# A change to a kernel

A Trainium2 kernel in raw Bass. Each change is traced through the code before it is run; then its result is given, and at the end why.

## The inputs

From the reference program:

~~~python
D_MODEL = 1024
BATCH = 1
SEQ = 256
DEPTH = 2
HEAD_DIM = 64
N_RET = 6
N_NSA = 6
N_KV = 2
HPG = N_NSA // N_KV
N_GM = 4
GM_DIM = 64
RET_W = N_RET * HEAD_DIM
NSA_W = N_NSA * HEAD_DIM
GM_W = N_GM * GM_DIM
MIX_W = RET_W + NSA_W + GM_W
RET_CHUNK = 128
CMP_LEN = 32
CMP_STRIDE = 16
SEL_BLOCK = 64
N_SEL = 16
WINDOW = 512
Q_BLOCK = 128
GM_CHUNK = 128
N_BUCKETS = 32
MAX_DISTANCE = 128
ROPE_THETA = 10000.0
D_FF = -(-8 * D_MODEL // (3 * 256)) * 256
SPLIT_SIZES = (RET_W, RET_W, RET_W, RET_W, NSA_W, 3 * 2 * N_KV * HEAD_DIM, 3 * N_NSA, 2 * GM_W)
IN_W = sum(SPLIT_SIZES)
EPS = 1e-6
BIG = 1e9
NEG = -1e30
N_EVEN = (DEPTH + 1) // 2
N_ODD = DEPTH // 2
HGRN_DIM = D_MODEL // 2
HGRN_HEAD_DIM = 128
HGRN_HEADS = HGRN_DIM // HGRN_HEAD_DIM
HGRN_CHUNK = 64
S5_DIM = D_MODEL - HGRN_DIM
S5_GROUP = 16
S5_GROUPS = S5_DIM // S5_GROUP
S5_STATE = 64
S5_DT_MIN = 1e-3
S5_DT_MAX = 1e-1
EVEN_IN = 4 * HGRN_DIM + S5_DIM
MLA_HEADS = 8
MLA_Q_RANK = 384
MLA_KV_RANK = 256
CONV_W = 3
def setup_inputs(seed=0):
    out = dict(first_inputs(seed))
    for name, value in second_inputs(seed + 1).items():
        if name != "x":
            out[name + "_2"] = value
    return out
def setup_inputs(seed=0):
    import zlib
    import numpy as np
    out = dict(_drawn_inputs(seed))
    spreads = {}
    factors = {'nsa_q_gain': 8.0,
     'nsa_k_gain': 8.0,
     'gm_b': 5.1,
     'norm_mix_g_2': 3.899,
     'norm_ffn_g_2': 3.883,
     'final_norm_g_2': 8.285,
     'hgrn_norm_g_2': 8.0,
     's5_a_re_2': 64.0,
     's5_a_im_2': 47.624,
     's5_log_dt_2': 50.2,
     's5_b_re_2': 64.0,
     's5_b_im_2': 64.0,
     's5_c_re_2': 64.0,
     's5_c_im_2': 64.0,
     's5_b_glu_2': 25.153,
     'mla_q_norm_g_2': 8.0,
     'mla_kv_norm_g_2': 8.0,
     'ffn_conv_b_2': 5.701}
    for name, (base, spread) in spreads.items():
        noise = np.random.default_rng([zlib.crc32(name.encode()), seed]).standard_normal(out[name].shape)
        drawn = base * np.exp(spread * noise) if base else spread * noise
        out[name] = __import__('jax').numpy.asarray(drawn.astype(out[name].dtype))
    for name, factor in factors.items():
        out[name] = (out[name] * factor).astype(out[name].dtype)
    return out
~~~

## The kernel

This version passes the check below. Parts that the changes do not touch are left out, as marked.

~~~python
from contextlib import ExitStack
import numpy as np
import concourse.bass as bass
from concourse import mybir
F32 = mybir.dt.float32
F32R = mybir.dt.float32r
I32 = mybir.dt.int32
ALU = mybir.AluOpType
ACT = mybir.ActivationFunctionType
AX_X = mybir.AxisListType.X
P = 128
T = 256
NT = T // P
D = 1024
KC = D // P
DEPTH = 2
HD = 64
NH = 6
HPG = 3
RET_W = NH * HD
IN_W = 3218
O_RQ, O_RK, O_RV, O_RG = 0, RET_W, 2 * RET_W, 3 * RET_W
O_NQ = 4 * RET_W
O_KV = O_NQ + RET_W
O_NG = O_KV + 768
O_GM = O_NG + 18
GM_W = 256
NCMP = 15
CMP_LEN, CMP_STRIDE = 32, 16
# ... lines 30 to 34 left out
COLS = 512
# ... lines 36 to 40 left out
HC = 64
# ... lines 42 to 53 left out
def shape_constants():
    f = np.float32
    p = np.arange(P)
    ident = np.eye(P, dtype=f)
# ... lines 58 to 69 left out
    decay = dec[:, :P, :].transpose(1, 0, 2).astype(f)
# ... lines 71 to 89 left out
        self.own, self.others = {}, {}
    def made(self, sem):
        self.own[sem.name] = self.own.get(sem.name, 0) + 1
        return self.own[sem.name]
    def next(self, sem, n=1):
        self.others[sem.name] = self.others.get(sem.name, 0) + n
        return self.others[sem.name]
# ... lines 97 to 99 left out
    def turn(self):
        return self.free[self.n % len(self.free)], self.n // len(self.free)
    def fill(self, name):
        self.at[name] = self.n
        self.n += 1
        return self.bank(name)
    def bank(self, name):
        return self.t[:, self.at[name] % len(self.full), :]
    def fills(self, name):
        return self.full[self.at[name] % len(self.full)], 1
    def filled(self, name):
        return self.full[self.at[name] % len(self.full)], self.at[name] // len(self.full) + 1
    def frees(self, name):
        return self.free[self.at[name] % len(self.free)], 1
    def freed(self, name):
        return self.free[self.at[name] % len(self.free)], self.at[name] // len(self.free) + 1
class Weights:
# ... lines 117 to 123 left out
    def load(self, name):
        slot = len(self.pieces) % len(self.landed)
        self.count[slot] += 16 * len(self.manifest[name][1])
        self.pieces.append([name, slot, self.count[slot], None])
        return self.landed[slot], self.count[slot]
    def plain(self):
        name, slot = self.pieces[-1][:2]
        return self.raw[:, slot, 0:self.size(name)]
    def release(self, sem, value):
        self.pieces[-1][3] = (sem, value)
# ... lines 134 to 152 left out
def build(nc, a, out):
    ctx = ExitStack()
    with ctx:
# ... lines 156 to 161 left out
        rows = sb("rows", [P, NT, D])
        hTh = sb("hTh", [P, KC, T], F32R)
        hTl = sb("hTl", [P, KC, T], F32R)
        NRAW, NPAIR, PIECE = 3, 3, 2048
        wraw = sb("wraw", [P, NRAW, PIECE])
        wpair = sb("wpair", [P, NPAIR, 2, PIECE], F32R)
        ident = sb("ident", [P, P])
# ... lines 169 to 182 left out
        ss = sb("ss", [P, 64])
        rs = sb("rs", [P, 64])
# ... lines 185 to 191 left out
        arena = sb("arena", [P, ARENA])
# ... lines 193 to 201 left out
        proj = c1("p (t n) -> p t n", NT * IN_W, t=NT)
        decay = c1("p (h n) -> p h n", NH * T, h=NH)
        bias = c1("p (h n) -> p h n", NH * 3 * P, h=NH)
        peT = c1("p (j k) -> p j k", 2 * DEPTH * CMP_LEN, rows=HD, j=2 * DEPTH)
        gains = c1("p (l k d) -> p l k d", DEPTH * 4 * HD, l=DEPTH, k=4)
        gmws = c1("p (l g n) -> p l g n", DEPTH * 4 * P, l=DEPTH, g=4)
        cw2 = c1("p (j n) -> p j n", DEPTH * 2 * HD, rows=HD, j=2 * DEPTH)
        qk = c1(None, 6 * T)
        qTr, kTr = (qk[:, k * 3 * T:(k + 1) * 3 * T].rearrange("p (b n) -> p b n", b=3) for k in range(2))
        probs = [qk[:, 0:512], qk[:, 512:1024], proj[:, 0, 0:512], proj[:, 1, 0:512]]
# ... lines 212 to 214 left out
        blocks = c1(None, 2 * CMP_LEN * 30)
        blk = blocks[0:HD].rearrange("p (j l n) -> p j l n", j=2, l=CMP_LEN)
        pcT = blocks[0:16, 0:NT * NH * P].rearrange("p (q n) -> p q n", q=NT * NH)
        onehot, line = blocks[0:NBUCKET + 1, 0:LINE], blocks[0:NH, LINE:2 * LINE]
        aT = proj[0:HD, :, 0:512].rearrange("p j (g n) -> p j g n", g=2)
        turned = c1(None, 1536)
        sT = turned.rearrange("p (b n) -> p b n", b=4)
        pT = turned.rearrange("p (b n) -> p b n", b=3)
        qn = c1("p (t n) -> p t n", NT * RET_W, t=NT)
        kn = c1("p (t n) -> p t n", NT * 256, t=NT)
        wsT = c1("p (g n) -> p g n", 4 * P, g=4)
        vn = c1("p (t n) -> p t n", NT * GM_W, t=NT)
        h1 = c1("p (j n) -> p j n", 2 * 30, rows=HD, j=2)
        kc = c1(None, 256, rows=16)
        kcn = c1(None, P, rows=16)
        s_c = c1("p (q n) -> p q n", NT * NH * NCMP, q=NT * NH)
# ... lines 231 to 241 stand in the diff
        sinT = c2("p (i n) -> p i n", ST * T, i=ST)
        eg = c2("p (t n) -> p t n", NT * 1024, t=NT)
        qTe = c2("p (h n) -> p h n", HG * T, h=HG)
        lf = c2("p (h n) -> p h n", HG * T, h=HG)
        key = c2("p (h n) -> p h n", HG * T, h=HG)
# ... lines 247 to 294 left out
        acc = Banks(accum, [sem(f"acc_full{i}") for i in range(4)], [sem(f"acc_free{i}") for i in range(4)])
        wk = Banks(work, [sem(f"work_full{i}") for i in range(4)], [sem(f"work_free{i}") for i in range(4)])
# ... lines 297 to 299 left out
        def panel(name, w, k, cols):
            c0, c1_ = cols
# ... lines 302 to 315 left out
        IN_COLS = [(c, min(c + COLS, IN_W)) for c in range(0, IN_W, COLS)]
# ... lines 317 to 357 left out
        S = {n: sem(n) for n in names}
        W = Weights(wraw, wpair, [sem(f"raw_in{i}") for i in range(NRAW)], S["w_low"], man)
# ... lines 360 to 363 left out
        def vec(at, n, src, slot=0):
# ... lines 365 to 397 left out
        def _(pe):
            ln, own = Counts(), S["pe_chain"]
            mm = nc.tensor.matmul
            tr = nc.tensor.transpose
# ... lines 402 to 421 left out
            def rows_by(name, width):
                b = []
                for t in range(NT):
                    pe.wait_ge(*acc.turn())
                    b.append(acc.fill(name + (t,)))
                per = min(KC, PIECE // width)
                for u in range(KC // per):
                    pe.wait_ge(*W.parts((name, u)))
                    w = [m.rearrange("p (c n) -> p c n", c=per) for m in W.pair()]
                    for t in range(NT):
                        for k in range(per):
                            c = u * per + k
                            i = mm3(b[t][:, 0:width], hT_at(c, slice(t * P, (t + 1) * P)), [m[:, k, :] for m in w], c == 0, c == KC - 1)
                        if u == KC // per - 1:
                            i.then_inc(*acc.fills(name + (t,)))
                    if u < KC // per - 1:
                        piece_used(i)
                    else:
                        W.used(*acc.filled(name + (NT - 1,)))
# ... lines 441 to 454 left out
            def ffn(n, tag):
# ... lines 456 to 460 left out
                def gate_up(f):
                    pe.wait_ge(*wk.turn())
                    b = wk.fill(("gu", tag, f))
                    pe.wait_ge(*W.parts(("gu", tag, f)))
# ... lines 465 to 470 left out
                def down(s):
                    pe.wait_ge(*W.parts(("dn", tag, s)))
                    w = [m.rearrange("p (c n) -> p c n", c=FSTEP) for m in W.pair()]
                    pe.wait_ge(S["hid_ready"], ln.next(S["hid_ready"], FSTEP))
                    for t in range(NT):
                        x_ = slice(t * P, (t + 1) * P)
# ... lines 477 to 483 left out
                    if s < NSTEP - 1:
                        i.then_inc(S["down_done"], 1)
                        W.used(S["down_done"], (NSTEP - 1) * tag + s + 1)
                    else:
                        W.used(*acc.filled(("y", tag, 3)))
# ... lines 489 to 497 left out
            for k, n in enumerate((NVEC, 88, 88)):
                pe.wait_ge(*wk.turn())
                b = wk.fill(("vec", k))
                tr(b[:, 0:n], vraw[0:n, k, :], ident[0:n, 0:n]).then_inc(*wk.fills(("vec", k)))
            pe.wait_ge(*wk.turn())
            b = wk.fill(("pe",))
            tr(b[0:HD, 0:P], peraw, ident[:]).then_inc(*wk.fills(("pe",)))
            pe.wait_ge(*wk.turn())
            b = wk.fill(("line",))
# ... lines 507 to 514 stand in the diff
                        pe.wait_ge(*wk.turn())
                        b = wk.fill(("rT", l, t, k))
                        for q in range(3):
# ... lines 518 to 523 stand in the diff
                    o.append(acc.fill(("ro", l, t)))
                def ret_out(h):
                    pe.wait_ge(*wk.freed(("rs", l, h)))
                    s = sT[:, h % 4, :]
                    e = slice(h * HD, (h + 1) * HD)
                    v = [proj[:, t, O_RV + h * HD:O_RV + (h + 1) * HD] for t in range(NT)]
                    i = mm(o[0][:, e], s[:, 0:P], v[0], start=True, stop=True)
                    if h == NH - 1:
                        i.then_inc(*acc.fills(("ro", l, 0)))
                    mm(o[1][:, e], s[:, P:2 * P], v[0], start=True, stop=False)
                    i = mm(o[1][:, e], s[:, 2 * P:3 * P], v[1], start=False, stop=True)
                    if h == NH - 1:
# ... lines 536 to 551 stand in the diff
                    for g in range(2):
                        for t in range(NT):
# ... lines 554 to 559 stand in the diff
                    b = wk.fill(("nqT", l, t))
                    for q in range(3):
                        i = tr(b[:, q * P:(q + 1) * P], qn[:, t, q * P:(q + 1) * P], ident[:])
                    i.then_inc(*wk.fills(("nqT", l, t)))
                pe.wait_ge(*wk.turn())
                b = wk.fill(("nkT", l))
                for br in range(2):
                    for t in range(NT):
                        i = tr(b[:, (br * NT + t) * P:(br * NT + t + 1) * P], kn[:, t, br * P:(br + 1) * P], ident[:])
                i.then_inc(*wk.fills(("nkT", l)))
                pe.wait_ge(*wk.turn())
                b = wk.fill(("wsT", l))
# ... lines 572 to 587 stand in the diff
                for j in range(2):
                    for g in range(2):
                        c = (j * 2 + g) * HD
                        i = mm(b[0:NCMP, c:c + HD], h1[:, j, g * NCMP:(g + 1) * NCMP], cw2[:, 2 * l + j, :], start=True, stop=True)
                i.then_inc(*wk.fills(("kc", l)))
# ... lines 593 to 595 left out
                for g in range(4):
                    i = mm(b[:, g * P:(g + 1) * P].rearrange("p (t n) -> p t n", t=NT), wsT[:, g, :],
                           vn[:, :, g * HD:(g + 1) * HD], start=True, stop=True)
# ... lines 599 to 602 left out
                tr(b[:, 0:NCMP], kcn[0:NCMP, :], ident[0:NCMP, 0:NCMP]).then_inc(*wk.fills(("kcT", l)))
                pe.wait_ge(*wk.freed(("nkT", l)))
                pe.wait_ge(*wk.freed(("kcT", l)))
                for g in range(2):
                    pe.wait_ge(*wk.turn())
                    b = wk.fill(("sc", l, g))
                    r = slice(HD * g, HD * g + HD)
                    for t in range(NT):
                        for q in range(HPG):
                            c = (t * HPG + q) * 16
                            i = mm(b[:, c:c + NCMP], qTn[r, q, t * P:(t + 1) * P], kTc[r, 0:NCMP], start=True, stop=True)
# ... lines 614 to 616 left out
                def score(n):
                    t, h = steps[n]
                    g, q = h // HPG, h % HPG
                    r = slice(HD * g, HD * g + HD)
# ... lines 621 to 695 left out
            for g in (1, 0, 2, 3, 4):
# ... lines 697 to 699 left out
                for q in range(2):
                    pe.wait_ge(*acc.turn())
                    b = acc.fill(("even", g, q))
                    pe.wait_ge(*W.parts((("even", g), q)))
# ... lines 704 to 738 left out
            for n in range(NCH):
# ... lines 740 to 742 left out
                for h in range(HG):
                    dst = o[t][po:po + HC, h * P:(h + 1) * P]
# ... lines 745 to 856 left out
            for n in range(len(steps) + LAG + 1):
                if n < len(steps):
# ... lines 859 to 864 left out
                    mm(b[:, 0:K], qrT[r, h // 2, t * P:(t + 1) * P], krT[r, 0:K], start=False, stop=True).then_inc(*wk.fills(("ms", n)))
# ... lines 866 to 894 left out
        def _(act):
            ln, own = Counts(), S["act_chain"]
            fn = nc.scalar.activation
            def norm():
                for t in range(NT):
                    act.wait_ge(S["x_ready"], ln.next(S["x_ready"]))
                    fn(rows[:, t, :], x[:, t, :], ACT.Square, accum_out=ss[:, t:t + 1]).then_inc(S["norm_sums"], 1)
            highs = [0]
            def split_high(n):
                for k in range(highs[0], min(highs[0] + n, len(W.split))):
                    act.wait_ge(*W.loaded(k))
                    if k >= NPAIR:
                        act.wait_ge(*W.emptied(k))
                    fn(W.pair(k)[0], W.source(k), ACT.Copy).then_inc(S["w_high"], 1)
                    highs[0] = k + 1
            def hT_high(n, t, q):
                act.wait_ge(*wk.freed(("T", n, t, q)))
                fn(hTh[:, 4 * q:4 * q + 4, t * P:(t + 1) * P], stage[:, q, :].rearrange("p (k n) -> p k n", k=4), ACT.Copy).then_inc(S["hT_high"], 1)
# ... lines 913 to 917 left out
            def mixed_high(l):
                for t in range(NT):
                    for q in range(2):
                        act.wait_ge(*wk.filled(("T", ("mixed", l), t, q)))
                        b = wk.bank(("T", ("mixed", l), t, q)).rearrange("p (k n) -> p k n", k=4)
                        fn(hTh[:, 4 * q:4 * q + 4, t * P:(t + 1) * P], b, ACT.Copy).then_inc(S["hT_high"], 1)
# ... lines 924 to 938 left out
            def ffn(n, tag):
                normed_high(n)
                v = vecs[:, tag - 1, :] if tag >= 2 else None
                for s in range(NSTEP):
# ... lines 943 to 946 left out
                    for f in chunks:
# ... lines 948 to 951 left out
                        if tag < 2:
                            fn(sg[:, f % 4, :], b[:, 0:T], ACT.Silu).then_inc(S["act_silu"], 1)
                        else:
                            fn(sg[:, f % 4, :], b[:, 0:T], ACT.Identity, scale=v[:, 44 + f:45 + f], bias=v[:, 66 + f:67 + f]).then_inc(S["conv_in"], 1)
                    if tag >= 2:
                        for f in chunks:
                            act.wait_ge(S["conv_done"], ln.next(S["conv_done"]))
                            fn(sg[:, f % 4, :], sg[:, f % 4, :], ACT.Silu).then_inc(S["act_silu"], 1)
                    split_high(1)
                    for f in chunks:
# ... lines 962 to 964 left out
                        fn(hidh[:, f % 4, :], sg[:, f % 4, :], ACT.Copy).then_inc(S["hid_high"], 1)
                    if s:
                        split_high(1)
            act.dma_start(ident[:], a["const_ident"]).then_inc(S["ident_in"], 16)
            for dst, src in P1:
                act.dma_start(dst, src, allow_slow_non_contiguous=True).then_inc(S["params_in"], 16)
            for dst, src in TABLES:
                act.dma_start(dst, src, allow_slow_non_contiguous=True).then_inc(S["tables_in"], 16)
# ... lines 973 to 976 left out
            fn(line, b[0:NH, :], ACT.Copy).then_inc(*wk.frees(("line",)))
# ... lines 978 to 982 left out
            for l in range(DEPTH):
# ... lines 984 to 986 left out
                if l == 0:
                    act.wait_ge(S["line_out"], 16)
                    for h in range(NH):
                        act.dma_start(bias[:, h, :], bass.AP(bias_line, h * P * LINE + P - 1, [[LINE - 1, P], [1, 3 * P]])).then_inc(S["bias_in"], 16)
                for g, (c0, c1_) in enumerate(IN_COLS):
                    if g < 5:
                        split_high(1)
                    for t in range(NT):
                        act.wait_ge(*acc.filled(("in", l, g, t)))
                        b = acc.bank(("in", l, g, t))
# ... lines 997 to 1017 stand in the diff
                    fn(qTn[:, :, t * P:(t + 1) * P], b[:, 0:384].rearrange("p (b n) -> p b n", b=3), ACT.Copy).then_inc(*wk.frees(("nqT", l, t)))
# ... lines 1019 to 1028 stand in the diff
                def exps(n):
                    t, h = n // NH, n % NH
                    K = P * (t + 1)
                    act.wait_ge(S["scores_ready"], ln.next(S["scores_ready"]))
                    for br in range(2):
# ... lines 1034 to 1036 left out
                def probsT(n):
# ... lines 1038 to 1046 left out
                    fn(pT[:, n % 3, 0:w], b[:, 0:w], ACT.Copy).then_inc(*wk.frees(("pT", l, n)))
                for n in range(NT * NH + LAG):
                    if n < NT * NH:
                        exps(n)
                    if n == 0:
                        for k in range(3):
                            act.wait_ge(*wk.filled(("pcT", l, k)))
                            b = wk.bank(("pcT", l, k))
                            fn(pcT[0:NCMP, 4 * k:4 * k + 4, :], b[0:NCMP, :].rearrange("p (q n) -> p q n", q=4), ACT.Copy).then_inc(*wk.frees(("pcT", l, k)))
# ... lines 1056 to 1061 left out
                if l == DEPTH - 1:
                    act.wait_ge(S["mixed"], ln.next(S["mixed"], DEPTH))
                    for dst, src in P2:
                        act.dma_start(dst, src, allow_slow_non_contiguous=True).then_inc(S["s5_params_in"], 16)
# ... lines 1066 to 1069 left out
            for g in (1, 0, 2, 3, 4):
                if g < 4:
                    split_high(1)
                for q in range(2):
# ... lines 1074 to 1077 left out
                    elif g in (0, 4):
                        dst = qTe if g == 0 else uT
                        fn(dst[:, 2 * q:2 * q + 2, :].rearrange("p h n -> p (h n)"), b, ACT.Copy).then_inc(*acc.frees(("even", g, q)))
                    else:
                        fn(eg[:, q, (g - 2) * 512:(g - 1) * 512], b, ACT.Copy).then_inc(*acc.frees(("even", g, q)))
# ... lines 1083 to 1096 left out
            for t in range(NT):
                act.wait_ge(*wk.filled(("kkT", t)))
                b = wk.bank(("kkT", t))
                fn(kk[:, t].rearrange("p h n -> p (h n)"), b, ACT.Copy).then_inc(*wk.frees(("kkT", t)))
            act.wait_ge(*acc.freed(("even", 3, 1)))
            fn(eg[:, :, 512:1024], eg[:, :, 512:1024], ACT.Silu).then_inc(S["silu_ready"], 1)
            act.wait_ge(S["silu_ready"], ln.made(S["silu_ready"]))
            for t in range(NT):
                act.wait_ge(*wk.freed(("eT", t)))
                fn(hTh[:, 0:4, t * P:(t + 1) * P], stage[:, t, :].rearrange("p (k n) -> p k n", k=4), ACT.Copy).then_inc(S["hT_high"], 1)
            for q in range(4):
                act.wait_ge(*acc.freed(("sy", q)))
                fn(zT[:, q, :], uT[:, q, :], ACT.Gelu_apprx_tanh).then_inc(S["s5_z"], 1)
# ... lines 1110 to 1123 left out
            for q in range(2):
                act.wait_ge(S["z_gated"], ln.next(S["z_gated"]))
                fn(hTh[:, 4 + 2 * q:6 + 2 * q, :], zT[:, 2 * q:2 * q + 2, :], ACT.Copy, scale=0.5).then_inc(S["hT_high"], 1)
# ... lines 1127 to 1139 left out
            for g, (c0, c1_) in enumerate(ODD_COLS):
                for t in range(NT):
                    act.wait_ge(*acc.filled(("odd", g, t)))
                    b = acc.bank(("odd", g, t))
                    fn(oin[:, t, c0:c1_], b[:, 0:c1_ - c0], ACT.Copy).then_inc(*acc.frees(("odd", g, t)))
            for q in range(4):
                act.wait_ge(*acc.filled(("qn", q)))
                b = acc.bank(("qn", q))
                fn(qnT[:, 2 * q:2 * q + 2, :].rearrange("p h n -> p (h n)"), b, ACT.Copy).then_inc(*acc.frees(("qn", q)))
                act.wait_ge(*acc.filled(("qr", q)))
                b = acc.bank(("qr", q))
                fn(qr[:, :, q * P:(q + 1) * P], b[:, 0:T].rearrange("p (t n) -> p t n", t=NT), ACT.Copy).then_inc(*acc.frees(("qr", q)))
            for g in range(2):
                for q in range(2 * g, 2 * g + 2):
                    act.wait_ge(*acc.filled(("kn", q)))
                    b = acc.bank(("kn", q))
                    fn(knT[:, 2 * q:2 * q + 2, :].rearrange("p h n -> p (h n)"), b, ACT.Copy).then_inc(*acc.frees(("kn", q)))
                for t in range(NT):
                    act.wait_ge(*acc.filled(("v", t, g)))
                    b = acc.bank(("v", t, g))
                    fn(vt[:, t, g * 512:(g + 1) * 512], b, ACT.Copy).then_inc(*acc.frees(("v", t, g)))
            for t in range(NT):
                act.wait_ge(*wk.filled(("qrT", t)))
                b = wk.bank(("qrT", t))
                fn(qrT[:, :, t * P:(t + 1) * P], b.rearrange("p (b n) -> p b n", b=4), ACT.Copy).then_inc(*wk.frees(("qrT", t)))
# ... lines 1165 to 1194 left out
        def _(pool):
# ... lines 1196 to 1217 left out
            def s5_tables():
# ... lines 1219 to 1280 left out
                for r, (f1, f2, op) in enumerate(((cr, ci, ALU.subtract), (ci, cr, ALU.add))):
# ... lines 1282 to 1285 left out
                    for g in range(2):
                        p_ = slice(64 * g, 64 * g + 64)
                        to = S["s5_pad"] if r and g else own
# ... lines 1289 to 1295 left out
                while n < T:
# ... lines 1297 to 1307 left out
                    to = S["table_done"] if 2 * n == T else own
# ... lines 1309 to 1350 left out
        def _(dve):
# ... lines 1352 to 1354 left out
            def over(ap, n):
                return ap.unsqueeze(len(ap.shape)).to_broadcast(list(ap.shape) + [n])
# ... lines 1357 to 1360 left out
            def split_low(n):
                for k in range(lows[0], min(lows[0] + n, len(W.split))):
                    dve.wait_ge(S["w_high"], k + 1)
                    hi, lo = W.pair(k)
                    tt(lo, W.source(k), hi, ALU.subtract).then_inc(S["w_low"], 1)
                    lows[0] = k + 1
            def into_hT(n, gain):
# ... lines 1368 to 1371 left out
                for t in range(NT):
                    for q in range(2):
# ... lines 1374 to 1378 left out
                        tt(stage[:, q, :].rearrange("p (k n) -> p k n", k=4), b, over(vecs[:, 0, gain + 4 * q:gain + 4 * q + 4], P), ALU.mult).then_inc(*wk.frees(("T", n, t, q)))
# ... lines 1380 to 1444 left out
            def combine(l, t):
# ... lines 1446 to 1450 left out
                dst = rows[:, t, RET_W:2 * RET_W].rearrange("p (h d) -> p h d", d=HD)
                for br in range(3):
# ... lines 1453 to 1455 left out
                    tt(o, b, over(gate[:, t, :, br], HD), ALU.mult).then_inc(*acc.frees(("no", l, t, br)))
                    dve.wait_ge(*acc.freed(("no", l, t, br)))
                    if br:
                        to = S["mixed"] if t and br == 2 else own
                        tt(dst, dst, o, ALU.add).then_inc(to, 1)
                        dve.wait_ge(to, ln.made(to))
            dve.wait_ge(S["x_in"], 16)
            dve.sem_inc(S["x_ready"], NT)
            for k, n in enumerate((NVEC, 88, 88)):
# ... lines 1465 to 1470 left out
            v.tensor_copy(peT[:].rearrange("p j k -> p (j k)"), b[0:HD, 0:P]).then_inc(*wk.frees(("pe",)))
# ... lines 1472 to 1485 left out
            dve.wait_ge(own, ln.made(own))
            ts(lbt[:, 12:16], lbt[:, 8:12], -0.5, 0.5, ALU.mult, ALU.add).then_inc(own, 1)
            dve.wait_ge(own, ln.made(own))
            tt(lbt[:, 8:12], lbt[:, 8:12], lbt[:, 12:16], ALU.add).then_inc(own, 1)
            dve.wait_ge(own, ln.made(own))
# ... lines 1491 to 1503 stand in the diff
                sq = nsq.rearrange("p (t n) -> p t n", t=NT)
                tt(sq, q3, q3, ALU.mult).then_inc(own, 1)
                dve.wait_ge(own, ln.made(own))
                ssv = ss[:, 4:24].rearrange("p (t n) -> p t n", t=NT)
                v.tensor_reduce(ss[:, 4:16].rearrange("p (t h) -> p t h", t=NT), sq.rearrange("p t (h d) -> p t h d", d=HD), AX_X, ALU.add).then_inc(own, 1)
                dve.wait_ge(own, ln.made(own))
                sk4 = sk.rearrange("p (t b n) -> p t b n", t=NT, b=2)
                for t in range(NT):
# ... lines 1512 to 1517 stand in the diff
                    qv = qn[:, t, :].rearrange("p (q g d) -> p g q d", q=HPG, g=2)
                    src = proj[:, t, O_NQ:O_KV].rearrange("p (g q d) -> p g q d", q=HPG, g=2)
                    tt(qv, src, over(rs[:, 4 + t * NH:4 + (t + 1) * NH].rearrange("p (g q) -> p g q", g=2), HD), ALU.mult).then_inc(own, 1)
                    dve.wait_ge(own, ln.made(own))
                    stt(qn[:, t, :].rearrange("p (h d) -> p h d", d=HD), qn[:, t, :].rearrange("p (h d) -> p h d", d=HD), HD ** -0.5,
                                across(gains[:, l, 0, :], 1, NH), ALU.mult, ALU.mult).then_inc(own, 1)
                    dve.wait_ge(own, ln.made(own))
                    kv_ = kn[:, t, :].rearrange("p (b g d) -> p b g d", b=2, g=2)
                    tt(kv_, k4[:, t].rearrange("p b (g d) -> p b g d", g=2),
                               over(rs[:, 16 + 4 * t:20 + 4 * t].rearrange("p (b g) -> p b g", b=2), HD), ALU.mult).then_inc(own, 1)
                    dve.wait_ge(own, ln.made(own))
# ... lines 1529 to 1555 stand in the diff
                               over(rs[:, 24 + 4 * t:28 + 4 * t], HD), ALU.mult).then_inc(own, 1)
                    dve.wait_ge(own, ln.made(own))
                dve.wait_ge(*wk.filled(("wsT", l)))
                b = wk.bank(("wsT", l)).rearrange("p (g n) -> p g n", g=4)
# ... lines 1560 to 1575 stand in the diff
                dve.wait_ge(*wk.freed(("kc", l)))
                tt(kcn[0:NCMP, :], kc[0:NCMP, 0:P], kc[0:NCMP, 0:P], ALU.mult).then_inc(own, 1)
                dve.wait_ge(own, ln.made(own))
                v.tensor_reduce(ss[0:NCMP, 32:34], kcn[0:NCMP, :].rearrange("p (g d) -> p g d", g=2), AX_X, ALU.add).then_inc(S["head_sums"], 1)
                dve.wait_ge(S["head_sums"], ln.made(S["head_sums"]))
                dve.wait_ge(S["head_scale"], ln.next(S["head_scale"], 2))
                kc3 = kcn[0:NCMP, :].rearrange("p (g d) -> p g d", g=2)
                tt(kc3, kc[0:NCMP, 0:P].rearrange("p (g d) -> p g d", g=2), over(rs[0:NCMP, 32:34], HD), ALU.mult).then_inc(own, 1)
                dve.wait_ge(own, ln.made(own))
                tt(kc3, kc3, across(gains[0:NCMP, l, 1, :], 1, 2), ALU.mult).then_inc(S["kc_rows"], 1)
# ... lines 1586 to 1588 left out
                v.tensor_copy(kTc[:, 0:NCMP], b[:, 0:NCMP]).then_inc(*wk.frees(("kcT", l)))
                if l == 0:
                    dve.wait_ge(S["bias_in"], 16 * NH)
                for g in range(2):
                    dve.wait_ge(*wk.filled(("sc", l, g)))
                    b = wk.bank(("sc", l, g))[:, 0:NT * HPG * 16].rearrange("p (q n) -> p q n", n=16)
                    for t in range(NT):
                        at = (1 - t) * P + CMP_LEN - 1
                        i = tt(s_c[:, t * NH + g * HPG:t * NH + (g + 1) * HPG], b[:, t * HPG:(t + 1) * HPG, 0:NCMP],
                               bias[:, g * HPG:(g + 1) * HPG, at:at + 14 * CMP_STRIDE + 1:CMP_STRIDE], ALU.add)
# ... lines 1599 to 1604 left out
                v.tensor_reduce(nmax[:, 8:20], s_c, AX_X, ALU.max).then_inc(own, 1)
                dve.wait_ge(own, ln.made(own))
                tt(s_c, s_c, over(nmax[:, 8:20], NCMP), ALU.subtract).then_inc(S["cmp_scores"], 1)
                dve.wait_ge(S["cmp_scores"], ln.made(S["cmp_scores"]))
                dve.wait_ge(S["cmp_exp"], ln.next(S["cmp_exp"]))
                v.tensor_reduce(lsum[:, :, :, 0], s_c, AX_X, ALU.add).then_inc(own, 1)
# ... lines 1611 to 1614 left out
                for n in range(NT * NH):
# ... lines 1616 to 1624 left out
                    v.tensor_reduce(nmax[:, 2 * (n % 4):2 * (n % 4) + 2], s, AX_X, ALU.max, negate=True).then_inc(S["scores_ready"], 1)
                    if n == 1:
                        dve.wait_ge(*acc.filled(("gm", l)))
                        g_ = acc.bank(("gm", l)).rearrange("p (g t n) -> p g t n", g=4, t=NT)
                        for g in range(4):
                            dst = rows[:, :, 2 * RET_W + g * HD:2 * RET_W + (g + 1) * HD]
# ... lines 1631 to 1637 left out
                    if n == 2:
                        dve.wait_ge(S["silu_ready"], ln.next(S["silu_ready"]))
                        for t_ in range(NT):
                            r3 = ro[:, t_, :].rearrange("p (h d) -> p h d", d=HD)
                            tt(r3, r3, over(rs[:, 36 + NH * t_:36 + NH * (t_ + 1)], HD), ALU.mult).then_inc(own, 1)
                            dve.wait_ge(own, ln.made(own))
                        tt(ro, ro, proj[:, :, O_RG:O_NQ], ALU.mult).then_inc(own, 1)
                        dve.wait_ge(own, ln.made(own))
                    if n == 3:
                        dve.wait_ge(S["gates_ready"], ln.next(S["gates_ready"]))
# ... lines 1648 to 1658 left out
            for r in range(2):
                for key_, dst in (("bbT", bbT), ("cT", cT)):
# ... lines 1661 to 1665 left out
                    v.tensor_copy(dst[:, r].rearrange("p i n -> p (i n)"), b).then_inc(*wk.frees((key_, r)))
# ... lines 1667 to 1689 left out
            tt(chunks(lf), over(chunks(bcum)[:, :, HC - 1], HC), chunks(bcum), ALU.subtract).then_inc(S["hg_cum"], 1)
# ... lines 1691 to 1735 left out
            v.tensor_reduce(ss[:, 4:12], kk.rearrange("p t h n -> p (t h) n"), AX_X, ALU.add).then_inc(S["head_sums"], 1)
# ... lines 1737 to 1821 left out
            v.tensor_reduce(ss[:, 4:6], osq[:, :, 0:MQ], AX_X, ALU.add).then_inc(S["head_sums"], 1)
            dve.wait_ge(S["head_sums"], ln.made(S["head_sums"]))
            v.tensor_reduce(ss[:, 6:8], osq[:, :, MQ:MQ + MKV], AX_X, ALU.add).then_inc(S["head_sums"], 1)
# ... lines 1825 to 1832 left out
            for t in range(NT):
                ts(oin[:, t, 0:MQ], oin[:, t, 0:MQ], rs[:, 4 + t:5 + t], None, ALU.mult).then_inc(own, 1)
                dve.wait_ge(own, ln.made(own))
                to = S["odd_rows"] if t else own
# ... lines 1837 to 1925 left out
~~~

## The check

Each version is built for the chip and then run in the instruction-level simulator with its race detector on. The run must end, and the outputs must be finite and agree with the reference within bounds. A version can fail by a data race, a semaphore race, a deadlock, NaN or inf, wrong values, a read of memory that it has not written, or a refusal by the build. The simulator fills memory that was never written with NaN and refuses most reads of bytes that still belong to an earlier tile. The race detector takes semaphore waits and drains, with what follows from them, as order. Queue order serves between TensorE's matmuls and transposes, except in the row-tile case below; on another engine it does not order a compute instruction's write after an earlier compute instruction's read, whatever the distance. It also counts as data races, when nothing orders them, two engines on one PSUM bank and 32-partition quadrant, reads included; two matmuls from different row tiles of one tiling mode into one bank and quadrant; and two Pool instructions in which different Q7 cores both read or both write the same 16 partitions, the cores being counted from each operand's start partition. A wait on an engine's compute instruction covers its earlier compute instructions. Most reads of SBUF or PSUM bytes last written under another tensor's name are refused, padding included.

## Change 1, to the kernel above

~~~diff
--- before.py
+++ after.py
@@ -231,11 +231,12 @@
         nmax = c1(None, 32)
         lsum = c1("p (t h b) -> p t h b", 36, t=NT, h=NH)
         gate = c1("p (t h b) -> p t h b", 36, t=NT, h=NH)
-        rsq = osum = qn
+        osum = qn
+        rsq = rows[:, :, RET_W:2 * RET_W]
         free_rows = rows[:].rearrange("p t n -> p (t n)")
         rtmp = [free_rows[:, 0:768], free_rows[:, 768:1536], qk[:, 0:768], qk[:, 768:1536]]
-        nsq = free_rows[:, 0:768]
-        sk = free_rows[:, 1536:2048]
+        nsq = qn.rearrange("p t n -> p (t n)")
+        sk = vn.rearrange("p t n -> p (t n)")
         vraw = qn.rearrange("p t n -> p (t n)")[:, 0:3 * P].rearrange("p (k n) -> p k n", k=3)
         c2 = Carve()
         cosT = c2("p (i n) -> p i n", ST * T, i=ST)
@@ -507,8 +508,16 @@
             mm(b[0:NH, :], relb[:], onehot, start=True, stop=True).then_inc(*wk.fills(("line",)))
             for l in range(DEPTH):
                 hT_of(("mix", l))
-                for g, (c0, c1_) in enumerate(IN_COLS):
-                    rows_by(("in", l, g), c1_ - c0)
+                def in_panel(g):
+                    rows_by(("in", l, g), IN_COLS[g][1] - IN_COLS[g][0])
+                def ret_score(h):
+                    pe.wait_ge(*wk.turn())
+                    b = wk.fill(("rs", l, h))
+                    r = slice(HD * (h % 2), HD * (h % 2) + HD)
+                    mm(b[:, 0:T], kTr[r, h // 2, 0:P], qTr[r, h // 2, :], start=True, stop=True)
+                    mm(b[:, T:T + P], kTr[r, h // 2, P:T], qTr[r, h // 2, P:T], start=True, stop=True).then_inc(*wk.fills(("rs", l, h)))
+                for g in range(3):
+                    in_panel(g)
                 pe.wait_ge(S["rotated"], ln.next(S["rotated"]))
                 for t in range(NT):
                     for k, off in enumerate((O_RQ, O_RK)):
@@ -518,6 +527,10 @@
                             i = tr(b[:, q * P:(q + 1) * P], proj[:, t, off + q * P:off + (q + 1) * P], ident[:])
                         i.then_inc(*wk.fills(("rT", l, t, k)))
                 pe.wait_ge(*wk.freed(("rT", l, NT - 1, 1)))
+                in_panel(3)
+                for h in range(3):
+                    ret_score(h)
+                in_panel(4)
                 o = []
                 for t in range(NT):
                     pe.wait_ge(*acc.turn())
@@ -536,16 +549,10 @@
                         i.then_inc(*acc.fills(("ro", l, 1)))
                     else:
                         i.then_inc(S["ret_mixed"], 1)
-                for h in range(NH):
-                    pe.wait_ge(*wk.turn())
-                    b = wk.fill(("rs", l, h))
-                    r = slice(HD * (h % 2), HD * (h % 2) + HD)
-                    mm(b[:, 0:T], kTr[r, h // 2, 0:P], qTr[r, h // 2, :], start=True, stop=True)
-                    mm(b[:, T:T + P], kTr[r, h // 2, P:T], qTr[r, h // 2, P:T], start=True, stop=True).then_inc(*wk.fills(("rs", l, h)))
-                    if h >= 2:
-                        ret_out(h - 2)
-                ret_out(NH - 2)
-                ret_out(NH - 1)
+                for h in range(2):
+                    ret_out(h)
+                    ret_score(3 + h)
+                pe.wait_ge(*acc.freed(("in", l, 4, NT - 1)))
                 for j in range(2):
                     pe.wait_ge(*wk.turn())
                     b = wk.fill(("aT", l, j))
@@ -554,6 +561,22 @@
                             c = O_KV + j * P + g * HD
                             i = tr(b[0:HD, (g * NT + t) * P:(g * NT + t + 1) * P], proj[:, t, c:c + HD], ident[:])
                     i.then_inc(*wk.fills(("aT", l, j)))
+                ret_out(2)
+                ret_score(5)
+                in_panel(5)
+                for h in range(3, NH):
+                    ret_out(h)
+                in_panel(6)
+                pe.wait_ge(S["blocks_ready"], ln.next(S["blocks_ready"]))
+                pe.wait_ge(*wk.turn())
+                b = wk.fill(("h1", l))
+                for j in range(2):
+                    pe.wait_ge(*W.load(("w1", l, j)))
+                    w1 = W.plain()[0:HD].rearrange("p (l h) -> p l h", l=CMP_LEN)
+                    for k in range(CMP_LEN):
+                        i = mm(b[0:HD, j * 32:j * 32 + 30], w1[:, k, :], blk[:, j, k, :], start=(k == 0), stop=(k == CMP_LEN - 1))
+                    W.release(*wk.filled(("h1", l)))
+                i.then_inc(*wk.fills(("h1", l)))
                 pe.wait_ge(S["nsa_rows"], ln.next(S["nsa_rows"]))
                 for t in range(NT):
                     pe.wait_ge(*wk.turn())
@@ -572,16 +595,6 @@
                 for g in range(4):
                     i = tr(b[:, g * P:(g + 1) * P], gmws[:, l, g, :], ident[:])
                 i.then_inc(*wk.fills(("wsT", l)))
-                pe.wait_ge(S["blocks_ready"], ln.next(S["blocks_ready"]))
-                pe.wait_ge(*wk.turn())
-                b = wk.fill(("h1", l))
-                for j in range(2):
-                    pe.wait_ge(*W.load(("w1", l, j)))
-                    w1 = W.plain()[0:HD].rearrange("p (l h) -> p l h", l=CMP_LEN)
-                    for k in range(CMP_LEN):
-                        i = mm(b[0:HD, j * 32:j * 32 + 30], w1[:, k, :], blk[:, j, k, :], start=(k == 0), stop=(k == CMP_LEN - 1))
-                    W.release(*wk.filled(("h1", l)))
-                i.then_inc(*wk.fills(("h1", l)))
                 pe.wait_ge(*wk.freed(("h1", l)))
                 pe.wait_ge(*wk.turn())
                 b = wk.fill(("kc", l))
@@ -997,21 +1010,31 @@
                         fn(proj[:, t, c0:c1_], b[:, 0:c1_ - c0], ACT.Copy).then_inc(*acc.frees(("in", l, g, t)))
                     if g < 5:
                         split_high(1)
+                    if g == 2:
+                        act.wait_ge(*acc.freed(("in", l, 2, NT - 1)))
+                        fn(proj[:, :, O_RG:O_NQ], proj[:, :, O_RG:O_NQ], ACT.Silu).then_inc(S["silu_ready"], 1)
+                        for t in range(NT):
+                            for k, dst in enumerate((qTr, kTr)):
+                                act.wait_ge(*wk.filled(("rT", l, t, k)))
+                                b = wk.bank(("rT", l, t, k))
+                                fn(dst[:, :, t * P:(t + 1) * P], b[:, 0:384].rearrange("p (b n) -> p b n", b=3), ACT.Copy).then_inc(*wk.frees(("rT", l, t, k)))
+                    if g == 4:
+                        for j in range(2):
+                            act.wait_ge(*wk.filled(("aT", l, j)))
+                            b = wk.bank(("aT", l, j))
+                            fn(aT[:, j].rearrange("p g n -> p (g n)"), b[0:HD, :], ACT.Copy).then_inc(*wk.frees(("aT", l, j)))
+                    if g == 5:
+                        for t in range(NT):
+                            act.wait_ge(*acc.filled(("ro", l, t)))
+                            b = acc.bank(("ro", l, t))
+                            fn(rows[:, t, 0:RET_W], b[:, 0:RET_W], ACT.Copy).then_inc(*acc.frees(("ro", l, t)))
                 split_high(1)
-                for t in range(NT):
-                    for k, dst in enumerate((qTr, kTr)):
-                        act.wait_ge(*wk.filled(("rT", l, t, k)))
-                        b = wk.bank(("rT", l, t, k))
-                        fn(dst[:, :, t * P:(t + 1) * P], b[:, 0:384].rearrange("p (b n) -> p b n", b=3), ACT.Copy).then_inc(*wk.frees(("rT", l, t, k)))
                 act.wait_ge(*acc.freed(("in", l, 6, NT - 1)))
                 fn(proj[:, :, O_GM:IN_W], proj[:, :, O_GM:IN_W], ACT.Gelu_apprx_tanh).then_inc(S["gelu_ready"], 1)
-                act.wait_ge(S["gelu_ready"], ln.made(S["gelu_ready"]))
+                act.wait_ge(*wk.filled(("h1", l)))
+                b = wk.bank(("h1", l))
+                fn(h1, b[0:HD, 0:64].rearrange("p (j n) -> p j n", j=2)[:, :, 0:30], ACT.Gelu_apprx_tanh).then_inc(*wk.frees(("h1", l)))
                 fn(gate.rearrange("p t h b -> p t (h b)"), proj[:, :, O_NG:O_GM], ACT.Tanh, scale=0.5).then_inc(S["gates_ready"], 1)
-                act.wait_ge(S["gates_ready"], ln.made(S["gates_ready"]))
-                for j in range(2):
-                    act.wait_ge(*wk.filled(("aT", l, j)))
-                    b = wk.bank(("aT", l, j))
-                    fn(aT[:, j].rearrange("p g n -> p (g n)"), b[0:HD, :], ACT.Copy).then_inc(*wk.frees(("aT", l, j)))
                 for t in range(NT):
                     act.wait_ge(*wk.filled(("nqT", l, t)))
                     b = wk.bank(("nqT", l, t))
@@ -1019,10 +1042,6 @@
                 act.wait_ge(*wk.filled(("nkT", l)))
                 b = wk.bank(("nkT", l))
                 fn(kTn.rearrange("p b n -> p (b n)"), b, ACT.Copy).then_inc(*wk.frees(("nkT", l)))
-                act.wait_ge(*wk.filled(("h1", l)))
-                b = wk.bank(("h1", l))
-                fn(h1, b[0:HD, 0:64].rearrange("p (j n) -> p j n", j=2)[:, :, 0:30], ACT.Gelu_apprx_tanh).then_inc(*wk.frees(("h1", l)))
-                fn(proj[:, :, O_RG:O_NQ], proj[:, :, O_RG:O_NQ], ACT.Silu).then_inc(S["silu_ready"], 1)
                 act.wait_ge(S["cmp_scores"], ln.next(S["cmp_scores"]))
                 fn(s_c, s_c, ACT.Exp).then_inc(S["cmp_exp"], 1)
                 act.wait_ge(S["cmp_exp"], ln.made(S["cmp_exp"]))
@@ -1491,13 +1510,33 @@
             split_low(NPAIR - 1)
             for l in range(DEPTH):
                 into_hT(("mix", l), V_ATTN + KC * l)
-                split_low(5)
+                split_low(4)
+                def decay_scores(heads_):
+                    for h in heads_:
+                        dve.wait_ge(*wk.filled(("rs", l, h)))
+                        b = wk.bank(("rs", l, h))
+                        if h >= 4:
+                            dve.wait_ge(S["ret_mixed"], (NH - 1) * l + h - 3)
+                        tt(sT[:, h % 4, 0:T], b[:, 0:T], decay[:, h, :], ALU.mult)
+                        tt(sT[:, h % 4, T:T + P], b[:, T:T + P], decay[:, h, 0:P], ALU.mult).then_inc(*wk.frees(("rs", l, h)))
                 if l == 0:
                     dve.wait_ge(S["tables_in"], 16 * len(TABLES))
                 dve.wait_ge(*acc.freed(("in", l, 1, NT - 1)))
                 rotate(proj[:, :, 0:2 * RET_W].rearrange("p t (h d) -> p t h d", d=HD), rope[:, :, 0, :], rope[:, :, 1, :], 2 * NH, rtmp)
                 dve.sem_inc(S["rotated"], 1)
-                split_low(6)
+                split_low(4)
+                decay_scores(range(3))
+                split_low(2)
+                decay_scores(range(3, NH))
+                dve.wait_ge(*wk.freed(("aT", l, 1)))
+                for j in range(2):
+                    for g in range(2):
+                        src = aT[:, j, g, :]
+                        win = bass.AP(src.tensor, src.offset, [list(src.ap[0]), [1, CMP_LEN], [CMP_STRIDE, NCMP]])
+                        to = S["blocks_ready"] if j and g else own
+                        tt(blk[:, j, :, g * NCMP:(g + 1) * NCMP], win, over(peT[:, 2 * l + j, :], NCMP), ALU.add).then_inc(to, 1)
+                        dve.wait_ge(to, ln.made(to))
+                split_low(1)
                 dve.wait_ge(*acc.freed(("in", l, 5, NT - 1)))
                 q3 = proj[:, :, O_NQ:O_KV]
                 k4 = proj[:, :, O_KV + 256:O_KV + 768].rearrange("p t (b n) -> p t b n", b=2)[:, :, :, 0:P]
@@ -1512,6 +1551,12 @@
                     tt(sk4[:, t], k4[:, t], k4[:, t], ALU.mult).then_inc(own, 1)
                     dve.wait_ge(own, ln.made(own))
                 v.tensor_reduce(ss[:, 16:24], sk.rearrange("p (q d) -> p q d", d=HD), AX_X, ALU.add).then_inc(S["head_sums"], 1)
+                dve.wait_ge(S["head_sums"], ln.made(S["head_sums"]))
+                dve.wait_ge(S["gelu_ready"], ln.next(S["gelu_ready"]))
+                zv = proj[:, :, O_GM + GM_W:IN_W]
+                tt(vn, zv, zv, ALU.mult).then_inc(own, 1)
+                dve.wait_ge(own, ln.made(own))
+                v.tensor_reduce(ss[:, 24:32].rearrange("p (t h) -> p t h", t=NT), vn.rearrange("p t (h d) -> p t h d", d=HD), AX_X, ALU.add).then_inc(S["head_sums"], 1)
                 dve.wait_ge(S["head_sums"], ln.made(S["head_sums"]))
                 dve.wait_ge(S["head_scale"], ln.next(S["head_scale"]))
                 for t in range(NT):
@@ -1529,27 +1574,12 @@
                     to = S["nsa_rows"] if t else own
                     tt(kv_, kv_, across(gains[:, l, 2:4, :], 2, 2), ALU.mult).then_inc(to, 1)
                     dve.wait_ge(to, ln.made(to))
-                for h in range(NH):
-                    dve.wait_ge(*wk.filled(("rs", l, h)))
-                    b = wk.bank(("rs", l, h))
-                    if h >= 4:
-                        dve.wait_ge(S["ret_mixed"], (NH - 1) * l + h - 3)
-                    tt(sT[:, h % 4, 0:T], b[:, 0:T], decay[:, h, :], ALU.mult)
-                    tt(sT[:, h % 4, T:T + P], b[:, T:T + P], decay[:, h, 0:P], ALU.mult).then_inc(*wk.frees(("rs", l, h)))
-                dve.wait_ge(S["gelu_ready"], ln.next(S["gelu_ready"]))
-                zv = proj[:, :, O_GM + GM_W:IN_W]
-                tt(vn, zv, zv, ALU.mult).then_inc(own, 1)
+                dve.wait_ge(*acc.freed(("ro", l, NT - 1)))
+                ro = rows[:, :, 0:RET_W]
+                tt(rsq, ro, ro, ALU.mult).then_inc(own, 1)
                 dve.wait_ge(own, ln.made(own))
-                v.tensor_reduce(ss[:, 24:32].rearrange("p (t h) -> p t h", t=NT), vn.rearrange("p t (h d) -> p t h d", d=HD), AX_X, ALU.add).then_inc(S["head_sums"], 1)
+                v.tensor_reduce(ss[:, 36:48].rearrange("p (t h) -> p t h", t=NT), rsq.rearrange("p t (h d) -> p t h d", d=HD), AX_X, ALU.add).then_inc(S["head_sums"], 1)
                 dve.wait_ge(S["head_sums"], ln.made(S["head_sums"]))
-                dve.wait_ge(*wk.freed(("aT", l, 1)))
-                for j in range(2):
-                    for g in range(2):
-                        src = aT[:, j, g, :]
-                        win = bass.AP(src.tensor, src.offset, [list(src.ap[0]), [1, CMP_LEN], [CMP_STRIDE, NCMP]])
-                        to = S["blocks_ready"] if j and g else own
-                        tt(blk[:, j, :, g * NCMP:(g + 1) * NCMP], win, over(peT[:, 2 * l + j, :], NCMP), ALU.add).then_inc(to, 1)
-                        dve.wait_ge(to, ln.made(to))
                 dve.wait_ge(S["head_scale"], ln.next(S["head_scale"]))
                 for t in range(NT):
                     tt(vn[:, t, :].rearrange("p (h d) -> p h d", d=HD), zv[:, t, :].rearrange("p (h d) -> p h d", d=HD),
@@ -1560,16 +1590,6 @@
                 tt(wsT, b, across(triu[:], 1, 4), ALU.mult).then_inc(*wk.frees(("wsT", l)))
                 dve.wait_ge(*wk.freed(("wsT", l)))
                 dve.sem_inc(S["gm_rows"], 1)
-                for t in range(NT):
-                    dve.wait_ge(*acc.filled(("ro", l, t)))
-                    b = acc.bank(("ro", l, t))
-                    v.tensor_copy(rows[:, t, 0:RET_W], b[:, 0:RET_W]).then_inc(*acc.frees(("ro", l, t)))
-                    dve.wait_ge(*acc.freed(("ro", l, t)))
-                ro = rows[:, :, 0:RET_W]
-                tt(rsq, ro, ro, ALU.mult).then_inc(own, 1)
-                dve.wait_ge(own, ln.made(own))
-                v.tensor_reduce(ss[:, 36:48].rearrange("p (t h) -> p t h", t=NT), rsq.rearrange("p t (h d) -> p t h d", d=HD), AX_X, ALU.add).then_inc(S["head_sums"], 1)
-                dve.wait_ge(S["head_sums"], ln.made(S["head_sums"]))
                 dve.wait_ge(*wk.filled(("kc", l)))
                 b = wk.bank(("kc", l))
                 v.tensor_copy(kc[0:NCMP, :], b[0:NCMP, 0:256]).then_inc(*wk.frees(("kc", l)))
~~~

### Trace

**Step 1. Hunks, in order.**
- Carve: `rsq` moves to `rows[:, :, 384:768]`, `nsq` to `qn` (768 wide), and `sk` to `vn` (512 wide).
- PE, input part: panels 0-2, then `rT`, panel 3, `ret_score` 0-2, panel 4, then the `ro` banks.
- PE, middle: `ret_out`/`ret_score` are interleaved with `aT`, panels 5 and 6, and `h1` (with the `w1` loads). The later `h1` block goes.
- ACT: Silu of `proj[:, :, 1152:1536]` and the `rT` copies come after g=2, the `aT` copies after g=4, and the `ro` copies into `rows[:, t, 0:384]` after g=5. The `h1` Gelu comes earlier. Two self-waits (`gelu_ready`, `gates_ready`) go.
- DVE: `split_low` 5+6 becomes 4+4+2+1. The decay products and `blk` move up, the `vn` sums move before the first `head_scale` wait, and the `ro` copies leave.

**Step 2. Weight pieces.** A 512-wide panel has `per = 4`, so two pieces. Panel 6 is 3218-3072 = 146 wide, so `per = 8`, one piece. That makes 13 pieces, numbered 0-12. DVE splits 2+1+4+4+2+1 = 14 (the first 1 in `into_hT`), as 2+1+5+6 did. The two `w1` loads still follow piece 12 and precede any later piece, so the load order is unchanged.

**Step 3. Can the splits deadlock?** ACT's opening count is in lines left out. Printed ACT splits through g=4 number ten, and ACT cannot pass g=6 without piece 12 split. The unchanged part of the passing code therefore needs three to be split beforehand. With three:
- g=0 splits 3, 4. g=1 splits 5, 6. g=2 splits 7, 8. g=3 splits 9, 10. g=4 splits 11, 12. The last call splits 13.
- Piece 8 needs piece 5 used (panel 2) and raw slot 2 freed by low 5. DVE's first `split_low(4)` covers 3-6 and stands before `rotate`. ACT therefore reaches the `rT` copies.
- Piece 9 needs piece 6 used, in panel 3. PE enters panel 3 after `rT` is freed, and DVE's second `split_low(4)` gives lows 7-10.
- Piece 12 needs piece 9 used and low 9. Both come without `aT`, which ACT waits for only afterwards.
- Piece 13 is raw load 15, slot 0, freed by low 12. DVE's `split_low(2)` gives low 12, and it stands before `blk` and before any wait on panel 5 or Gelu. No cycle here.

**Step 4. The `acc` banks.** Panels 0-4 take fills 0-9 and `ro` takes 10, 11 (banks 2, 3). Panel 5 takes 12, 13 (banks 0, 1). Panel 6 takes 14, 15 (banks 2, 3), so its turn needs `ro` freed. PE issues `ret_out(3..5)`, which fills `ro`, before `in_panel(6)`. ACT copies `ro` at the end of g=5, before it waits for panel 6. The circle is open.

**Step 5. The `wk` banks.** Per-layer relative fills: `rT` 0-3, `rs0` 4, `rs1` 5, `rs2` 6, `rs3` 7, `rs4` 8, `aT0` 9, `aT1` 10, `rs5` 11, `h1` 12, `nqT` 13-14, `nkT` 15, `wsT` 16, `kc` 17.
- `aT0` and `aT1` need `rs1` and `rs2` freed, which `decay_scores(range(3))` does.
- `rs5` needs `rs3` freed. DVE gets there after `split_low(2)` (pieces 11, 12), and ACT highs these before its `aT` wait.
- For h=4, `ret_mixed` must reach 5l+1, set by `ret_out(0)`. For h=5 it must reach 5l+2, set by `ret_out(1)`. PE issues both before `ret_score(5)`.
- `wsT` needs `h1` freed, done by ACT after Gelu. PE's `h1` needs `blocks_ready`, and DVE posts it before it waits for panel 5.

DVE then waits `gelu_ready`, which ACT posts before its `h1` wait. `nsa_rows` follows, then ACT's `nqT`. No cycle.

**Step 6. PSUM accumulation.** Does interleaving panels break `ro`? For each head, `o[1][:, e]` gets a `start=True` and a `start=False` matmul back to back, and all else between heads goes to other banks. The Trainium skill's PSUM page says a first matmul clears written bits, not data, over its bank and quadrants, so finished head columns survive. `ret_score` alternates row halves with the parity of h, but each head has its own bank, reused only after a free.

**Step 7. `aT` over `proj` columns 0:512.** These held rotated queries and part of the keys. PE's `rT` transposes were waited for by ACT before g=3. Values lie in 768:1152 and are not hit. The `aT` sources are 1920:2176, from panels 3 and 4. `pe.wait_ge(*acc.freed(("in", l, 4, NT - 1)))` covers both.

**Step 8. `qTr`/`kTr` over `rtmp` in `qk`.** ACT writes them after `rT` is filled, PE fills after `rotated`, and DVE posts that after `rotate`. The body of `rotate` is left out and unchanged. The Silu region 1152:1536 is disjoint from the rotated 0:768, and ACT first waits for panel 2's free.

**Step 9. `rows` now written by ACT.** `rows[:, t, 0:384]` was `rtmp` space and ends before `rotated`, so it precedes `ro`. The old `nsq` in `free_rows[:, 0:768]` would have collided with an early `ro` copy, but it is now in `qn`. The old `sk` at 1536:2048 is row 1, columns 512:1024, clear of `ro`, and has moved anyway. `rsq` in 384:768 is DVE's own; `dve.wait_ge(*acc.freed(("ro", l, NT - 1)))` precedes its read of `ro`, and its reduction is waited for through `head_sums` before `combine`.

**Step 10. `qn` and `vn` as scratch.** `sq` is reduced with a wait before `qv` writes `qn`. `sk` is reduced, then `head_sums` waited, before `tt(vn, zv, zv, ...)`. At l=1, PE's old `vn` reads are covered by DVE's `acc.filled(("gm", l))` wait, and the old `qn` reads end before the scores. `vraw` in `qn` was transposed before the first layer's panels.

**Step 11. Scale protocol.** Sums go out as 4:24, 24:32, 36:48, 32:34, and before the change in the same order. Waits on `head_scale` advance by 1, 1, 2. The first covers `rs[4:24]`, the second `rs[24:32]`. The count of four is unchanged, so the unseen Pool side, untouched, still meets the same ranges.

**Step 12. `blk` and `line`.** In layer 0, `line` shares `blocks` and is read by a DMA. ACT waits `line_out` before the panels, and DVE's `aT` wait follows from that. `pcT` of layer 0 was consumed long before.

**Step 13. Removed ACT self-waits.** `gate` reads 2688:2706, and Gelu writes 2706:3218, so they are disjoint. `gate`'s source was copied in g=5 and is covered by the free of panel 6. ACT does not reread `gate` in printed lines. Whether a left-out line later calls `made` on `gelu_ready` or `gates_ready`, whose counts would now be lower, cannot be seen.

**Step 14. Weighing.** Every traced cycle opens and each new overlay is ordered. The riskiest new access is ACT's copy of `ro` into `rows[:, t, 0:384]`, with panel 6 reusing those banks. It is closed by the moved `nsq`, the `rotated` chain and the ACT copy placed before g=6. The forecast is a pass, with remaining doubt in the left-out lines.

Verdict before the run: it passes the check (chance of passing: 84 in 100).

### Result

The version passed the check.

## Why change 1 passed

A near version failed with a data race:

~~~text
RaceCondition: Single-core race (core 0)
READ(arena) without proper synchronization with prior op WRITE(arena) which is Activation instruction #72, but this READ is only synchronized with Activation instructions through #71.
Prior Instruction I-8899 : ACT Activation wait:S[acc_full2]>=2 out=[dt.float32@arena_set+1536:[[21888, 128], [1, 512]]] in=[dt.float32@accum_set+1024:[[2048, 128], [1, 512]], 0, 1, 0] func=ActivationFunctionType.Copy  update:S[acc_free2]++1
[cut]
~~~

From that version to this one:

~~~diff
--- before.py
+++ after.py
@@ -532,12 +532,4 @@
                     ret_score(h)
                 in_panel(4)
-                for j in range(2):
-                    pe.wait_ge(*wk.turn())
-                    b = wk.fill(("aT", l, j))
-                    for g in range(2):
-                        for t in range(NT):
-                            c = O_KV + j * P + g * HD
-                            i = tr(b[0:HD, (g * NT + t) * P:(g * NT + t + 1) * P], proj[:, t, c:c + HD], ident[:])
-                    i.then_inc(*wk.fills(("aT", l, j)))
                 o = []
                 for t in range(NT):
@@ -558,7 +550,18 @@
                     else:
                         i.then_inc(S["ret_mixed"], 1)
-                for h in range(3):
+                for h in range(2):
                     ret_out(h)
                     ret_score(3 + h)
+                pe.wait_ge(*acc.freed(("in", l, 4, NT - 1)))
+                for j in range(2):
+                    pe.wait_ge(*wk.turn())
+                    b = wk.fill(("aT", l, j))
+                    for g in range(2):
+                        for t in range(NT):
+                            c = O_KV + j * P + g * HD
+                            i = tr(b[0:HD, (g * NT + t) * P:(g * NT + t + 1) * P], proj[:, t, c:c + HD], ident[:])
+                    i.then_inc(*wk.fills(("aT", l, j)))
+                ret_out(2)
+                ret_score(5)
                 in_panel(5)
                 for h in range(3, NH):
~~~

The sharpest risk is the early transpose of `proj[:, t, c:c + HD]` on PE. The sources are columns 1920:2176, written by ACT's copies of panel 3 (1536:2048) and panel 4 (2048:2560).

In the near version the `aT` block stood directly after `in_panel(4)`. That panel takes acc fills 8 and 9, whose turns wait only for fills 4 and 5, panel 2. The message names ACT's copy with `acc_full2>=2` at offset 1536. Bank 2's second fill is fill 6, panel 3, t=0. The unordered reader is likely the first `aT` transpose, at column 1920; the message does not name it.

In this version the `ro` turns (fills 10, 11) wait for fills 6 and 7 freed, which orders panel 3. `pe.wait_ge(*acc.freed(("in", l, 4, NT - 1)))` asks for fill 9 freed. By the stated check, a wait on an engine's compute instruction covers its earlier compute instructions, so both panels are landed. With the `ro` turns alone, no printed line would order panel 4's copies before the j=1 reads (not run).

The rule that decides is the check's: semaphore waits and drains count as order. The Trainium skill's architecture overview agrees that engines are independent unless a semaphore stands between them.

On a chip. No chip run of this version is shown, and a pass in the simulator leaves that open.

The trace in hindsight. The forecast was right. Step 7 decided it: source columns 1920:2176, panels 3 and 4, closed by the `freed` wait on panel 4. Step 14 ranked the `ro` copy as riskiest, while the near run failed at the `aT` reads; that is a ranking, and both accesses were closed.



Step 3 assumed three opening splits from left-out lines, step 11 leaned on the unseen Pool side, and step 13 left open a hidden `made` call. The pass settles these for the simulator: no hang, race or wrong value came from them.

To carry over. When PE reads of copied panels are moved up between matmul panels, list which panels' copies the bank turns already passed have waited for. The newest panels' copies, still in flight on ACT, need a wait that covers them, as the `freed` wait on panel 4 does here.
